# A change to a kernel

A Trainium2 kernel in raw Bass. Each change is traced through the code before it is run; then its result is given, and at the end why.

## The inputs

From the reference program:

~~~python
D_MODEL = 1024
BATCH = 1
SEQ = 512
DEPTH = 1
MIX_WIDTH = 512
RG_BLOCKS = 8
RG_BLOCK = MIX_WIDTH // RG_BLOCKS
RG_C = 8.0
CONV_WIDTH = 4
SB_HEADS = 8
SB_HEAD_DIM = MIX_WIDTH // SB_HEADS
Q_BLOCK = 128
HG_HEADS = 4
HG_KEY_DIM = MIX_WIDTH // HG_HEADS
HG_VAL_DIM = MIX_WIDTH // HG_HEADS
HG_CHUNK = 64
D_FF = 4 * D_MODEL
N_BRANCH = 3
N_NORMS = 4
EPS = 1e-6
LB_FLOOR = 1e-30
IN_WIDTHS = (MIX_WIDTH,) * 8 + (D_MODEL,) * 3
D_IN = 8 * MIX_WIDTH + 3 * D_MODEL
kernel_name = "hybrid_rglru_stickbreak_hgrn2_trunk"
_drawn_inputs = setup_inputs
def setup_inputs(seed: int = 0) -> dict:
    key = jax.random.key(seed)
    ks = jax.random.split(key, 20)
    f32 = jnp.float32
    nrm = lambda k, s: jax.random.normal(k, s, f32)
    x = nrm(ks[0], (BATCH, SEQ, D_MODEL))
    ln_gains = 1.0 + 0.02 * nrm(ks[1], (DEPTH, N_NORMS, D_MODEL))
    w_in = nrm(ks[2], (DEPTH, D_MODEL, D_IN)) * D_MODEL ** -0.5
    conv_w = nrm(ks[3], (DEPTH, CONV_WIDTH, MIX_WIDTH)) * CONV_WIDTH ** -0.5
    conv_b = 0.01 * nrm(ks[4], (DEPTH, MIX_WIDTH))
    rg_w_a = nrm(ks[5], (DEPTH, RG_BLOCKS, RG_BLOCK, RG_BLOCK)) * RG_BLOCK ** -0.5
    rg_b_a = 0.01 * nrm(ks[6], (DEPTH, MIX_WIDTH))
    rg_w_x = nrm(ks[7], (DEPTH, RG_BLOCKS, RG_BLOCK, RG_BLOCK)) * RG_BLOCK ** -0.5
    rg_b_x = 0.01 * nrm(ks[8], (DEPTH, MIX_WIDTH))
    u = jax.random.uniform(ks[9], (DEPTH, MIX_WIDTH), f32, minval=0.9, maxval=0.999)
    p = u ** (1.0 / RG_C)
    rg_lambda = jnp.log(p) - jnp.log1p(-p)
    lb_logits = 0.1 * nrm(ks[10], (DEPTH, MIX_WIDTH))
    hgrn_norm = 1.0 + 0.02 * nrm(ks[11], (DEPTH, HG_VAL_DIM))
    w_branch = nrm(ks[12], (DEPTH, N_BRANCH, MIX_WIDTH, D_MODEL)) * MIX_WIDTH ** -0.5
    w_out = nrm(ks[13], (DEPTH, D_MODEL, D_MODEL)) * D_MODEL ** -0.5
    w_up = nrm(ks[14], (DEPTH, D_MODEL, D_FF)) * D_MODEL ** -0.5
    w_down = nrm(ks[15], (DEPTH, D_FF, D_MODEL)) * D_FF ** -0.5
    return {"x": x, "ln_gains": ln_gains, "w_in": w_in, "conv_w": conv_w, "conv_b": conv_b,
            "rg_w_a": rg_w_a, "rg_b_a": rg_b_a, "rg_w_x": rg_w_x, "rg_b_x": rg_b_x,
            "rg_lambda": rg_lambda, "lb_logits": lb_logits, "hgrn_norm": hgrn_norm,
            "w_branch": w_branch, "w_out": w_out, "w_up": w_up, "w_down": w_down}
def setup_inputs(seed=0):
    import zlib
    import numpy as np
    out = dict(_drawn_inputs(seed))
    spreads = {}
    factors = {}
    for name, (base, spread) in spreads.items():
        noise = np.random.default_rng([zlib.crc32(name.encode()), seed]).standard_normal(out[name].shape)
        drawn = base * np.exp(spread * noise) if base else spread * noise
        out[name] = __import__('jax').numpy.asarray(drawn.astype(out[name].dtype))
    for name, factor in factors.items():
        out[name] = (out[name] * factor).astype(out[name].dtype)
    return out
~~~

## The kernel

This version passes the check below. Parts that the changes do not touch are left out, as marked.

~~~python
from contextlib import ExitStack
import concourse.bass as bass
from concourse import mybir
F32 = mybir.dt.float32
F32R = mybir.dt.float32r
I8 = mybir.dt.int8
ALU = mybir.AluOpType
ACT = mybir.ActivationFunctionType
P = 128
RAW = 4
MRAW = 4
RING = 8
# ... lines 13 to 16 left out
EXP_LN_SET = "natural_log_exp_and_others"
SIGMOID_SET = "sigmoid_and_others"
SILU_SET = "silu_and_others"
SQRT_SET = "sqrt_and_others"
GROUPS = [
# ... lines 22 to 32 left out
G_I, G_RG, G_Q, G_F, G_SQ, G_SK, G_SV = range(7)
# ... lines 34 to 37 left out
G_OUT = (20, 21)
RG_AT = 4 * G_RG
NS = 4 * len(GROUPS)
UNITS = [2 if kind == "br" else 4 for kind, _ in GROUPS]
FIRST_UNIT = [sum(UNITS[:g]) for g in range(len(GROUPS) + 1)]
NU = FIRST_UNIT[-1]
# ... lines 44 to 49 stand in the diff
YC_AT = 64
LEVELS = (32, 16, 8, 4, 2, 1)
# ... lines 52 to 59 stand in the diff
def trunk(nc, x, ln_gains, w_in, conv_w, conv_b, rg_w_a, rg_b_a, rg_w_x, rg_b_x,
          rg_lambda, lb_logits, hgrn_norm, w_branch, w_out, w_up, w_down, out):
    _, S, D = x.shape
    W = conv_b.shape[1]
    FF = w_up.shape[2]
    assert (S, D, W, FF) == (512, 1024, 512, 4096)
# ... lines 66 to 74 left out
    def unit_source(U):
        g = OWNER[U]
        u = U - FIRST_UNIT[g]
        kind, what = GROUPS[g]
# ... lines 79 to 81 left out
    with ExitStack() as ctx:
        def sb(name, shape, dt=F32):
            return ctx.enter_context(nc.sbuf_tensor(name, shape, dt))
        def sem(name):
            return ctx.enter_context(nc.semaphore(name))
# ... lines 87 to 90 left out
        yhi = sb("yhi", [P, 8, 512], F32R)
        ylo = sb("ylo", [P, 8, 512], F32R)
        raw = sb("raw", [P, RAW, 2, 512])
        arena = sb("arena", [P, 18944])
        def at(col, *dims):
            n = 1
            for d in dims:
                n *= d
            ap = arena[:, col:col + n]
            if len(dims) == 2:
                ap = ap.rearrange("p (a b) -> p a b", b=dims[1])
            return ap
        XPW = 515
        rg_xp = at(0, 4, XPW)
        rg_xc = at(14336, 4, 512)
        rg_m = at(8192, 4, 512)
        rg_u = at(10240, 4, 512)
        rg_a = at(16896, 4, 512)
        rg_wa = at(16384, 4, 128)
        rg_wx = at(5632, 4, 128)
        hg_b = at(0, 4, 512)
        hg_k = at(2048, 4, 512)
        hg_q = at(4096, 4, 512)
        hg_v = at(6144, 4, 512)
        lev_q = [at(12288, 512), at(12800, 512)]
        lev_k = [at(13312, 512), at(13824, 512)]
        attn_t = at(14336, 4, 128)
# ... lines 118 to 124 stand in the diff
        stick = [at(12288, 1280), at(13568, 1280)]
        merged = [at(512 * j, 512) for j in range(4)] + [at(14848 + 512 * j, 512) for j in range(4)]
        gates = [at(2048, 4, 512), at(4096, 4, 512), at(4096, 4, 512), at(2048, 4, 512),
                 at(4096, 4, 512), at(8192, 4, 512)]
        hg_g = at(10240, 4, 512)
        br_t = [at(12288, 512), at(13056, 512)]
# ... lines 131 to 151 left out
        scan_keep = sb("scan_keep", [P, 512])
# ... lines 153 to 172 left out
        raw_in = [sem(f"raw_in{i}") for i in range(RAW)]
        mraw_in = [sem(f"mraw_in{i}") for i in range(MRAW)]
        x_in = [sem(f"x_in{i}") for i in range(4)]
        x_again = sem("x_again")
        par_in = sem("par_in")
        gain0_in = sem("gain0_in")
        rgw_in = sem("rgw_in")
        hgain_in = sem("hgain_in")
        gains_in = sem("gains_in")
        out_sent = sem("out_sent")
        w_hi, w_lo = sem("w_hi"), sem("w_lo")
        tile_done = sem("tile_done")
        act_free, dve_free = sem("act_free"), sem("dve_free")
        act_step, dve_step, pool_step = sem("act_step"), sem("dve_step"), sem("pool_step")
        const_ready = sem("const_ready")
        par_t = sem("par_t")
        par_ready = sem("par_ready")
        chan_a, chan_d = sem("chan_a"), sem("chan_d")
        rgw_zero = sem("rgw_zero")
        sq_done, rms_done = sem("sq_done"), sem("rms_done")
# ... lines 193 to 200 stand in the diff
            sem(n) for n in ("q_sig", "f_ln", "f_abs", "f_lse", "f_k", "b_ready"))
        lev_d, lev_e, lev_qe, lev_ke, lev_p, lev_m = (sem(f"lev_{n}") for n in ("d", "e", "qe", "ke", "p", "m"))
        kd_t, kd_ready, kv_done, st_ready, o_done, o_ready = (
            sem(n) for n in ("kd_t", "kd_ready", "kv_done", "st_ready", "o_done", "o_ready"))
        on_a, on_d, g_ready, oc_ready, oc_t, yc_hi, yc_lo = (
            sem(n) for n in ("on_a", "on_d", "g_ready", "oc_ready", "oc_t", "yc_hi", "yc_lo"))
        z_done, sp_ln, sp_ready, sp_masked, suf_done, w_exp, w_ready, av_done, yb_hi, yb_lo = (
            sem(n) for n in ("z_done", "sp_ln", "sp_ready", "sp_masked", "suf_done", "w_exp", "w_ready",
                             "av_done", "yb_hi", "yb_lo"))
        gate_ready, merged_sum, merged_hi, merged_lo = (
            sem(n) for n in ("gate_ready", "merged_sum", "merged_hi", "merged_lo"))
        relu_done, hid_done, hid_hi, hid_lo = (sem(n) for n in ("relu_done", "hid_done", "hid_hi", "hid_lo"))
        sum_zero, y_done = sem("sum_zero"), sem("y_done")
        block = ctx.enter_context(nc.Block())
        def free_count(s):
            mine = (s // 4) in BY_ACT
            n = sum(1 for r in range(s + 1) if ((r // 4) in BY_ACT) == mine)
            return (act_free if mine else dve_free), n
# ... lines 219 to 232 left out
        def _(sp):
# ... lines 234 to 258 left out
            for U in range(RAW, NU):
                if U == FIRST_UNIT[G_GB[1] + 2]:
# ... lines 261 to 282 left out
        def _(pool):
            count = [0]
            def step(ins):
                count[0] += 1
                ins.then_inc(pool_step, 1)
                pool.wait_ge(pool_step, count[0])
# ... lines 289 to 292 left out
            step(g.affine_select(out=ident[:], in_=ident[:], compare_op=ALU.not_equal, fill=1.0, base=0,
                                 pattern=[[-1, P]], channel_multiplier=1))
            g.memset(nones[:], -1.0).then_inc(const_ready, 1)
            step(g.memset(ntri[:], -1.0))
            step(g.affine_select(out=ntri[:], in_=ntri[:], compare_op=ALU.is_ge, fill=0.0, base=0,
# ... lines 298 to 303 stand in the diff
            for l, m in enumerate(LEVELS):
                second = masks[:, l, :].rearrange("p (b two m) -> p b two m", two=2, m=m)[:, :, 1, :]
                nb = P // (2 * m)
                step(g.memset(second, 1))
                step(g.affine_select(out=second, in_=second, compare_op=ALU.is_ge, fill=0.0, base=0,
                                     pattern=[[-2 * m, nb], [0, m]], channel_multiplier=1))
                last = g.affine_select(out=second, in_=second, compare_op=ALU.is_ge, fill=0.0, base=m - 1,
                                       pattern=[[2 * m, nb], [0, m]], channel_multiplier=-1)
                if l < len(LEVELS) - 1:
                    step(last)
# ... lines 314 to 319 stand in the diff
                    r = 2 * p + i
                    if r == 0:
                        continue
                    pool.wait_ge(lev_e, 7 * h + r)
                    if r >= 3:
# ... lines 325 to 328 left out
                    if r == 7:
                        g.tensor_tensor(lev_k[i], hg_k[:, h], lev_q[i], ALU.mult).then_inc(lev_ke, 1)
                    else:
                        first = [halves(b, LEVELS[r - 1])[0] for b in (lev_k[i], hg_k[:, h], lev_q[i])]
                        g.tensor_tensor(*first, ALU.mult).then_inc(lev_ke, 1)
# ... lines 334 to 339 left out
            for s in range(NS):
                kind, what = GROUPS[s // 4]
                if kind == "br" and what[0]:
                    d = 4 * what[1] + s % 4
                    pool.wait_ge(*free_count(s))
                    g.tensor_tensor(merged[d], merged[d], br_t[d % 2], ALU.add).then_inc(merged_sum, 1)
                if RG_AT + 2 <= s < RG_AT + 6:
# ... lines 347 to 356 stand in the diff
                for a in range(8):
                    if s == ATT_S[a]:
                        pool.wait_ge(w_exp, a + 1)
                        causal(stick[a % 2], w_ready)
                for a in range(8):
# ... lines 362 to 367 left out
        def _(act):
            a_ = nc.scalar
            n = {}
            def mark(ins, s):
                n[s.name] = n.get(s.name, 0) + 1
                ins.then_inc(s, 1)
                n["last"] = (s, n[s.name])
            def after():
                act.wait_ge(*n["last"])
            def step(ins):
                mark(ins, act_step)
# ... lines 379 to 388 left out
            def tables(name):
                if loaded[0] != name:
                    a_.preload_act_table_set(name)
                    loaded[0] = name
# ... lines 393 to 398 left out
            def second_mean(t):
                act.wait_ge(mean_ready, t + 1)
                step(a_.activation(sq, x1[:, t], ACT.Square, accum_out=ss[:, t:t + 1]))
                after()
                mean_root(t)
            tables(SQRT_SET)
            act.wait_ge(const_ready, 1)
            for t in range(4):
                act.wait_ge(x_in[t], 16)
                step(a_.activation(xsq, xin[:, t], ACT.Square, accum_out=ss[:, t:t + 1]))
                after()
# ... lines 410 to 416 left out
            def channel_constants():
                act.wait_ge(par_ready, 1)
                tables(EXP_LN_SET)
                step(a_.activation(ca, c_lam, ACT.Abs))
                after()
                step(a_.activation(ca, ca, ACT.Exp, scale=-1.0))
                after()
                mark(a_.activation(ca, ca, ACT.Ln, bias=1.0), chan_a)
                act.wait_ge(chan_d, 2)
                mark(a_.activation(ln1mlb, cb, ACT.Ln, bias=1.0, scale=-1.0), chan_a)
# ... lines 427 to 434 stand in the diff
                if j == 0:
                    act.wait_ge(chan_d, 1)
                act.wait_ge(*r_there)
                mark(a_.activation(rg_m[:, j], rg_a[:, j], ACT.Tanh, scale=c8n[:, j:j + 1]), rg_tanh)
# ... lines 439 to 450 stand in the diff
                if first is not None:
                    act.wait_ge(*a_there)
                    step(a_.activation(a, a, ACT.Exp, scale=-1.0))
                    a_there = n["last"]
                if second is not None:
                    act.wait_ge(*b_there)
                    step(a_.activation(b, b, ACT.Exp, scale=-1.0))
                    b_there = n["last"]
                if first is not None:
                    act.wait_ge(*a_there)
                    mark(a_.activation(a, a, ACT.Ln, bias=1.0), f_ln)
                if second is not None:
                    act.wait_ge(*b_there)
                    mark(a_.activation(b, b, ACT.Ln, bias=1.0), f_lse)
                    mark(a_.activation(hg_k[:, second], hg_k[:, second], ACT.Exp, scale=-1.0,
                                       bias=ln1mlb[:, second:second + 1]), f_k)
            def level_exp(h, p):
                for i in range(2):
# ... lines 469 to 472 left out
                    if r == 7:
                        mark(a_.activation(lev_q[i], lev_q[i], ACT.Exp, scale=-1.0), lev_e)
                    else:
                        first, second = halves(lev_q[i], LEVELS[r - 1])
                        a_.activation(first, first, ACT.Exp, scale=-1.0)
                        mark(a_.activation(second, second, ACT.Exp), lev_e)
                if p == 3:
# ... lines 480 to 482 left out
                    step(a_.activation(dec[:], hg_b[:, h].rearrange("p (c n) -> p c n", n=64)[:, :, 63], ACT.Exp))
                    mark(a_.activation(qb, hg_b[:, h], ACT.Exp), kd_ready)
            for s in range(NS):
                g, j = divmod(s, 4)
                for U in SPLIT_AT[s]:
                    if U < NU:
# ... lines 489 to 499 stand in the diff
                if g == G_Q:
                    tables(SIGMOID_SET)
                    mark(a_.activation(hg_q[:, j], ps, ACT.Sigmoid), q_sig)
                if RG_AT + 2 <= s < RG_AT + 6:
                    rg_sigmoids(s - RG_AT - 2)
                if s == RG_AT + 5:
                    tables(EXP_LN_SET)
                    act.wait_ge(rg_tanh, 4)
                    for j4 in range(4):
                        mark(a_.activation(rg_a[:, j4], rg_a[:, j4], ACT.Exp, scale=c8[:, j4:j4 + 1]), rg_exp)
                if g == G_F:
                    forget_gate(j, j - 1 if j else None)
                if g == G_I:
                    mark(a_.activation(hg_v[:, j], ps, ACT.Copy), act_free)
                    if j == 3:
                        channel_constants()
                if g == G_SQ:
                    act.wait_ge(ya_lo, 1)
                    mark(a_.activation(sb_q[:, j], ps, ACT.Copy, scale=0.125), act_free)
                if g == G_SK:
                    mark(a_.activation(sb_k[:, j], ps, ACT.Copy), act_free)
# ... lines 521 to 528 stand in the diff
                    mark(a_.activation(yhi[:, 0:4], rg_m, ACT.Copy), ya_hi)
                for h, b in enumerate(HG_AT):
                    if s == b + 3:
                        act.wait_ge(kd_t, h + 1)
                        if h:
                            act.wait_ge(kv_done, h)
# ... lines 535 to 542 stand in the diff
                            mark(a_.activation(yhi[:, 4 + a // 2], pyb, ACT.Copy), yb_hi)
# ... lines 544 to 551 stand in the diff
                            act.wait_ge(lev_p, 28)
                            act.wait_ge(kd_t, 4)
                        else:
                            act.wait_ge(o_done, 4)
                        step(a_.activation(buf, pz[:, 0:1280], ACT.Abs))
                        after()
                        step(a_.activation(buf, buf, ACT.Exp, scale=-1.0))
                        after()
# ... lines 560 to 572 stand in the diff
                    act.wait_ge(av_done, 8)
                    for i in range(16):
                        t, h = divmod(i, 4)
                        step(a_.activation(hg_sq, hg_v[:, t, h * P:(h + 1) * P], ACT.Square,
                                           accum_out=hg_ss[:, i:i + 1]))
                        after()
                    tables(SQRT_SET)
                    mark(a_.activation(hg_ss[:], hg_ss[:], ACT.Sqrt, bias=epsb[:], scale=1.0 / P), on_a)
                for t in range(4):
                    if s == YC_AT + t:
                        act.wait_ge(oc_t, t + 1)
                        mark(a_.activation(yhi[:, 0:4, t * P:(t + 1) * P],
                                           pside[:, t % 2].rearrange("p (a b) -> p a b", b=P), ACT.Copy), yc_hi)
                if GROUPS[g][0] == "br" and GROUPS[g][1][0] == 2:
                    d = 4 * GROUPS[g][1][1] + j
                    act.wait_ge(merged_sum, 8 + d + 1)
                    mark(a_.activation(hhi[:, d], merged[d], ACT.Copy), merged_hi)
                if g in G_OUT:
                    half = g - G_OUT[0]
                    if half == 0 and j == 0:
                        act.wait_ge(merged_lo, 8)
                        tables(SQRT_SET)
                    part = o4[:, j, 512 * half:512 * half + 512]
                    mark(a_.activation(part, ps, ACT.Copy), act_free)
                    after()
                    if half == 0:
                        mark(a_.activation(sq[:, 0:512], part, ACT.Square, accum_out=ss_half[:, j:j + 1]), half_sum)
                        after()
                    else:
                        step(a_.activation(sq[:, 0:512], part, ACT.Square, accum_out=ss[:, j:j + 1]))
                        after()
# ... lines 604 to 607 left out
                        else:
                            act.wait_ge(xn_t, 4 + j - 1)
                            round_t(yhi, j - 2, 2 * (j % 2))
            second_mean(2)
            second_mean(3)
            for t in (2, 3):
                act.wait_ge(xn_t, 4 + t + 1)
                round_t(yhi, t, 2 * (t % 2))
            def mlp(f, g):
                for j in range(4):
# ... lines 618 to 627 left out
                    elif f is LAST:
                        half = g - 2
                        act.wait_ge(dve_free, DVE_FREE0 + 8 * (NF - 1) + 4 * half + j + 1)
                        part = o4[:, j, 512 * half:512 * half + 512]
                        if half == 0:
                            mark(a_.activation(sq[:, 0:512], part, ACT.Square, accum_out=ss_half[:, j:j + 1]), half_sum)
                            after()
                        else:
                            step(a_.activation(sq[:, 0:512], part, ACT.Square, accum_out=ss[:, j:j + 1]))
                            after()
# ... lines 638 to 647 left out
        def _(dve):
            v = nc.vector
            n = {}
            def mark(ins, s):
                n[s.name] = n.get(s.name, 0) + 1
                ins.then_inc(s, 1)
                n["last"] = (s, n[s.name])
            def after():
                dve.wait_ge(*n["last"])
            def step(ins):
                mark(ins, dve_step)
            def split_lo(U):
                dve.wait_ge(w_hi, U + 1)
                mark(v.tensor_tensor(wlo[:, U % RING], raw[:, U % RAW], whi[:, U % RING].bitcast(F32), ALU.subtract), w_lo)
            def split_lo_mlp(f, u):
                dve.wait_ge(w_hi, 16 * f + (NU + u + 1))
                v.tensor_tensor(wlo[:, (NU + u) % RING], mraw[:, u % MRAW],
                                whi[:, (NU + u) % RING].bitcast(F32), ALU.subtract).then_inc(w_lo, 1)
            def take(dst, s):
                dve.wait_ge(tile_done, s + 1)
                mark(v.tensor_copy(dst, pmain[:, s % 2]), dve_free)
            def half_to_mean(t, n_sums):
                dve.wait_ge(half_sum, n_sums)
                mark(v.tensor_scalar(ms_half[:, t:t + 1], ss_half[:, t:t + 1], 1.0 / D, EPS, ALU.mult, ALU.add), half_mean)
            def norm_scale(dst, src, t, gain, done):
                step(v.reciprocal(rstd[:, t:t + 1], ss[:, t:t + 1]))
                after()
                mark(v.scalar_tensor_tensor(dst, src, rstd[:, t:t + 1], gain, ALU.mult, ALU.mult), done)
            def rest_t(hi, lo, t, bank):
                src = pside[:, bank:bank + 2, :].rearrange("p a (b n) -> p (a b) n", n=P)
                mark(v.tensor_tensor(lo[:, :, t * P:(t + 1) * P], src, hi[:, :, t * P:(t + 1) * P].bitcast(F32),
                                     ALU.subtract), h_lo)
# ... lines 680 to 692 left out
            def channel_constants():
                dve.wait_ge(par_t, 1)
                mark(v.tensor_copy(par[:], ph[0][:, 0:NPAR]), par_ready)
                after()
                dve.wait_ge(chan_a, 1)
                step(v.tensor_scalar(cb, c_lam, 0.0, None, ALU.min))
                after()
                step(v.tensor_tensor(ca, ca, cb, ALU.subtract))
                after()
                step(v.tensor_scalar(c8n, ca, RG_C, None, ALU.mult))
                mark(v.tensor_scalar(c8, ca, -RG_C, None, ALU.mult), chan_d)
                after()
                step(v.tensor_tensor(cb, c_lb, c_lb, ALU.subtract))
                after()
                step(v.tensor_scalar(cc, cb, 1.0, None, ALU.add))
                after()
                mark(v.tensor_tensor(cb, cc, cc, ALU.subtract), chan_d)
                after()
                mark(v.tensor_scalar(cc, cb, LB_FLOOR, 2.0 ** 50, ALU.max, ALU.mult), chan_d)
                dve.wait_ge(chan_a, 3)
                mark(v.tensor_scalar(lnlb, lnlb, -50.0 * 0.6931471805599453, None, ALU.add), chan_d)
                after()
                mark(v.tensor_tensor(ln_diff, ln1mlb, lnlb, ALU.subtract), chan_d)
                step(v.memset(rg_xp[:, :, 0:3], 0.0))
                after()
# ... lines 718 to 733 stand in the diff
                    if r == 0:
                        continue
                    if 8 * h + r >= 2:
                        prev = 8 * h + r - 2
                        if prev % 8:
                            dve.wait_ge(lev_ke, 7 * (prev // 8) + prev % 8)
                        if prev % 8 not in (0, 7):
                            dve.wait_ge(lev_p, 7 * (prev // 8) + prev % 8 + 1)
                    if r == 7:
                        b64 = hg_b[:, h].rearrange("p (c n) -> p c n", n=64)
                        mark(v.tensor_tensor(lev_q[i].rearrange("p (c n) -> p c n", n=64), b64,
                                             b64[:, :, 63:64].to_broadcast((P, 8, 64)), ALU.subtract), lev_d)
                    else:
                        m = LEVELS[r - 1]
                        bb = hg_b[:, h].rearrange("p (c n) -> p c n", n=2 * m)
                        mark(v.tensor_tensor(lev_q[i].rearrange("p (c n) -> p c n", n=2 * m), bb,
                                             bb[:, :, m - 1:m].to_broadcast((P, S // (2 * m), 2 * m)),
                                             ALU.subtract), lev_d)
                for i in range(2):
# ... lines 753 to 756 left out
                    dst = halves(lev_q[i], LEVELS[r - 1])[1]
                    mark(v.tensor_tensor(dst, halves(hg_q[:, h], LEVELS[r - 1])[1], dst, ALU.mult), lev_qe)
                if p == 3:
                    dve.wait_ge(kd_ready, 2 * h + 1)
                    mark(v.tensor_tensor(qb, hg_q[:, h], qb, ALU.mult), lev_qe)
            def merged_rest(d):
                dve.wait_ge(merged_hi, d + 1)
                mark(v.tensor_tensor(hlo[:, d], merged[d], hhi[:, d].bitcast(F32), ALU.subtract), merged_lo)
            def level_merge(h, p):
                for i in range(2):
# ... lines 767 to 770 left out
                    ps = ph[i].rearrange("p (a b) -> p a b", b=P)
                    if r == 0:
                        if h:
                            dve.wait_ge(kv_done, h)
                        mark(v.tensor_tensor(attn_t, ps, ident[:].unsqueeze(1).to_broadcast((P, 4, P)), ALU.mult), lev_m)
                    else:
                        after()
                        second = [b.rearrange("p t (b two m) -> p t b two m", two=2, m=LEVELS[r - 1])[:, :, :, 1, :]
                                  for b in (attn_t, masks[:, r - 1:r], ps)]
                        second[1] = second[1].to_broadcast((P, 4, P // (2 * LEVELS[r - 1]), LEVELS[r - 1]))
                        mark(v.copy_predicated(*second), lev_m)
            for s in range(NS):
# ... lines 783 to 800 stand in the diff
                if g == G_RG:
                    take(rg_xp[:, j, 3:XPW], s)
                    after()
                    step(v.tensor_scalar(rg_xc[:, j], rg_xp[:, j, 0:512], c_conv(0, j), c_convb[:, j:j + 1],
                                         ALU.mult, ALU.add))
                    for k in range(1, 4):
                        after()
                        ins = v.scalar_tensor_tensor(rg_xc[:, j], rg_xp[:, j, k:k + 512], c_conv(k, j), rg_xc[:, j],
                                                     ALU.mult, ALU.add)
                        mark(ins, rg_conv) if k == 3 else step(ins)
                if g == G_Q:
                    dve.wait_ge(q_sig, j + 1)
                    mark(v.tensor_tensor(hg_q[:, j], ps, hg_q[:, j], ALU.mult), dve_free)
                if g == G_F:
                    if j == 0:
                        dve.wait_ge(const_ready, 2)
# ... lines 817 to 824 stand in the diff
                if s == RG_AT + 8:
                    dve.wait_ge(rg_mult, 1)
                    step(v.memset(rg_m[:, :, 0:1], 1.0))
                    after()
                    step(v.tensor_tensor(rg_u, rg_u, rg_m, ALU.mult))
                    after()
                if s == RG_AT + 9:
                    for j4 in range(4):
                        mark(v.tensor_tensor_scan(rg_m[:, j4], rg_a[:, j4], rg_u[:, j4], 0.0,
                                                  ALU.mult, ALU.add), rg_out)
                for h, b in enumerate(HG_AT):
                    if b <= s < b + 4:
                        level_merge(h, s - b)
                    if s == b + 4:
# ... lines 839 to 841 left out
                        for c in range(7):
                            kv = pside[:, 1 + c % 2, (c // 2) * P:(c // 2 + 1) * P]
                            if c == 0:
                                mark(v.tensor_copy(states[:, 0], kv), st_ready)
                            else:
# ... lines 847 to 853 stand in the diff
                    if g == gg:
                        if gg == G_GA[0] and j in (0, 3):
                            dve.wait_ge(lev_ke, 21 if j == 0 else 28)
                        if gg == G_GC[1] and j == 0:
                            dve.wait_ge(z_done, 8)
# ... lines 859 to 865 left out
                for a in range(8):
                    if s == ATT_S[a] and a % 2:
                        dve.wait_ge(yb_hi, a // 2 + 1)
                        mark(v.tensor_tensor(ylo[:, 4 + a // 2], pyb, yhi[:, 4 + a // 2].bitcast(F32), ALU.subtract), yb_lo)
                for a in range(8):
                    if s == ATT_Z[a]:
                        dve.wait_ge(sp_ln, a + 1)
                        mark(v.scalar_tensor_tensor(stick[a % 2], pz[:, 0:1280], 0.0, stick[a % 2],
                                                    ALU.max, ALU.add), sp_ready)
                if GROUPS[g][0] == "br":
                    branch, half = GROUPS[g][1]
# ... lines 877 to 880 left out
                    if branch == 0:
                        mark(v.tensor_tensor(merged[d], ps, gate, ALU.mult), dve_free)
                    else:
                        if d >= 2 or branch == 2:
                            dve.wait_ge(merged_sum, 8 * (branch - 1) + d - 1)
                        mark(v.tensor_tensor(br_t[d % 2], ps, gate, ALU.mult), dve_free)
                    if branch == 2 and d:
                        merged_rest(d - 1)
                if s == ON_AT + 1:
# ... lines 890 to 892 left out
                    after()
                    for i in range(16):
                        t, h = divmod(i, 4)
                        o = hg_v[:, t, h * P:(h + 1) * P]
                        mark(v.scalar_tensor_tensor(o, o, hg_rstd[:, i:i + 1], hgain, ALU.mult, ALU.mult), on_d)
                if s == 4 * G_G + 3:
                    dve.wait_ge(g_ready, 1)
                    dve.wait_ge(on_d, 16)
                    for t in range(4):
                        mark(v.tensor_tensor(hg_v[:, t], hg_v[:, t], hg_g[:, t], ALU.mult), oc_ready)
                if s == 4 * G_OUT[0]:
                    merged_rest(7)
                for t in range(4):
                    if s == YC_AT + t:
                        dve.wait_ge(yc_hi, t + 1)
                        mark(v.tensor_tensor(ylo[:, 0:4, t * P:(t + 1) * P],
                                             pside[:, t % 2].rearrange("p (a b) -> p a b", b=P),
                                             yhi[:, 0:4, t * P:(t + 1) * P].bitcast(F32), ALU.subtract), yc_lo)
                if g == G_OUT[0]:
                    half_to_mean(j, j + 1)
                if g == G_OUT[1]:
# ... lines 914 to 916 left out
                    if j >= 2:
                        dve.wait_ge(h_hi, 4 + j - 1)
                        rest_t(yhi, ylo, j - 2, 2 * (j % 2))
# ... lines 920 to 924 left out
                    after()
                    mark(v.tensor_tensor(x1[:, j], x1[:, j], o4[:, j], ALU.add), mean_ready)
# ... lines 927 to 929 left out
            for t in (2, 3):
                dve.wait_ge(h_hi, 4 + t + 1)
                rest_t(yhi, ylo, t, 2 * (t % 2))
            def mlp(f, g):
                if g == 2:
                    dve.wait_ge(sum_zero, 1)
                for j in range(4):
# ... lines 937 to 939 left out
                    if g < 2:
# ... lines 941 to 943 left out
                        v.scalar_tensor_tensor(hid[k % 2], mlp_tile(f, k), 0.0, relu[k % 2],
                                               ALU.max, ALU.mult).then_inc(hid_done, 1)
                        dve.wait_ge(hid_hi, 8 * rnd(f) + (k + 1))
                        v.tensor_tensor(hlo[:, k], hid[k % 2], hhi[:, k].bitcast(F32), ALU.subtract).then_inc(hid_lo, 1)
                    else:
# ... lines 949 to 951 left out
                        v.tensor_tensor(part, part, mlp_tile(f, k), ALU.add).then_inc(dve_free, 1)
                        if f is LAST and half == 0:
                            half_to_mean(j, 4 + j + 1)
                        if f is LAST and half == 1:
                            dve.wait_ge(rms_done, 12 + j + 1)
                            step(v.reciprocal(rstd[:, j:j + 1], ss[:, j:j + 1]))
                            after()
                            for c in (slice(0, 512), slice(512, 1024)):
                                step(v.scalar_tensor_tensor(o4[:, j, c], o4[:, j, c], rstd[:, j:j + 1], gain3[:, c],
                                                            ALU.mult, ALU.mult))
                                after()
                                mark(v.tensor_tensor(o4[:, j, c], o4[:, j, c], x1[:, j, c], ALU.add), y_done)
# ... lines 964 to 971 left out
        def _(pe):
# ... lines 973 to 995 left out
            def main(s):
                g, j = divmod(s, 4)
                kind = GROUPS[g][0]
# ... lines 999 to 1002 left out
                y0 = 0 if kind != "br" else (0, 4, 0)[GROUPS[g][1][0]]
                for k in range(nk):
                    if j == 0 and k % 2 == 0:
                        pe.wait_ge(w_lo, FIRST_UNIT[g] + k // 2 + 1)
                    if kind == "out" and s == 4 * G_OUT[0]:
                        pe.wait_ge(merged_lo, k + 1)
                    w = ring(FIRST_UNIT[g], k)
                    if kind in ("feat", "br"):
                        left = tuple(x[:, j * P:(j + 1) * P] for x in w)
                        right = (hhi[:, k], hlo[:, k]) if kind == "feat" else (yhi[:, y0 + k], ylo[:, y0 + k])
# ... lines 1013 to 1019 left out
            def rg_gates(j):
                pe.wait_ge(rg_conv, j + 1)
# ... lines 1022 to 1024 left out
                else:
                    pe.wait_ge(rg_sig, 2 * j)
                mm(ph[0], rg_wa[:, j], rg_xc[:, j], start=True, stop=True)
                mm(ph[1], rg_wx[:, j], rg_xc[:, j], start=True, stop=True).then_inc(rg_gate, 1)
            def levels(h, p):
                for i in range(2):
                    r = 2 * p + i
                    if r == 7:
# ... lines 1033 to 1035 left out
                        transposes(lev_k[1], 0, 4).then_inc(kd_t, 1)
                        continue
                    if r == 0:
                        pe.wait_ge(b_ready, h + 1)
                        pe.wait_ge(f_k, h + 1)
                        pe.wait_ge(*free_count(4 * G_Q + 3))
                        kk, qq = hg_k[:, h], hg_q[:, h]
                    else:
                        pe.wait_ge(lev_ke, 7 * h + r)
                        pe.wait_ge(lev_qe, 7 * h + r)
                        kk, qq = lev_k[i], lev_q[i]
                    if h == 0 and r < 2:
                        pe.wait_ge(rg_sig, 8)
# ... lines 1049 to 1120 left out
            for s in range(NS):
                if s == 4 * 8:
                    pe.wait_ge(ya_lo, 1)
                if GROUPS[s // 4] == ("br", (1, 0)) and s % 4 == 0:
# ... lines 1125 to 1138 left out
                main(s)
                if RG_AT + 2 <= s < RG_AT + 6:
                    rg_gates(s - RG_AT - 2)
                for h, b in enumerate(HG_AT):
                    if s == b + 4:
                        chunk_products(h)
# ... lines 1145 to 1151 stand in the diff
                        att_out(a)
                for a in range(8):
                    if s == ATT_Z[a]:
                        att_z(a)
                for t in range(4):
                    if s == YC_AT + t:
# ... lines 1158 to 1163 left out
            def mlp(f, g):
                for j in range(4):
                    k = 4 * g + j
                    if k in (0, 1):
                        pe.wait_ge(dve_free, 8 * rnd(f) + (DVE_FREE0 - 1 + k))
                    elif k < 10:
                        pe.wait_ge(hid_done, 8 * rnd(f) + (k - 1))
                    else:
                        pe.wait_ge(dve_free, 8 * rnd(f) + (DVE_FREE0 + k - 9))
                    dst = mlp_tile(f, k)
                    for kt in range(8):
# ... lines 1175 to 1179 left out
                        if g < 2:
                            last = product(dst, tuple(x[:, j * P:(j + 1) * P] for x in w),
                                           (yhi[:, kt], ylo[:, kt]), kt, 7)
# ... lines 1183 to 1188 left out
            for half in range(2):
                pe.wait_ge(h_lo, 6 + 2 * half)
                tok = slice(256 * half, 256 * half + 256)
                for j in range(4):
                    for kt in range(8):
                        if half == 0 and j == 0 and kt % 2 == 0:
                            pe.wait_ge(w_lo, NU + kt // 2 + 1)
                        last = product(mlp_tile(0, j)[:, tok], tuple(x[:, j * P:(j + 1) * P] for x in ring(NU, kt)),
                                       (yhi[:, kt, tok], ylo[:, kt, tok]), kt, 7)
# ... lines 1198 to 1209 left out
def kernel(**inputs):
# ... lines 1211 to 1216 left out
    for name in _INS:
        a = _np.ascontiguousarray(inputs[name])
        arrays[f"in_{name}"] = a
        args.append(nc.dram_tensor(f"in_{name}", a.shape, _mybir.dt.from_np(a.dtype), kind="ExternalInput").ap())
    shape = inputs["x"].shape
    args.append(nc.dram_tensor("out_x", shape, _mybir.dt.float32, kind="ExternalOutput").ap())
# ... lines 1223 to 1225 left out
~~~

## The check

Each version is built for the chip and then run in the instruction-level simulator with its race detector on. The run must end, and the outputs must be finite and agree with the reference within bounds. A version can fail by a data race, a semaphore race, a deadlock, NaN or inf, wrong values, a read of memory that it has not written, or a refusal by the build. The simulator fills memory that was never written with NaN and refuses most reads of bytes that still belong to an earlier tile. The race detector takes semaphore waits and drains, with what follows from them, as order. Queue order serves between TensorE's matmuls and transposes, except in the row-tile case below; on another engine it does not order a compute instruction's write after an earlier compute instruction's read, whatever the distance. It also counts as data races, when nothing orders them, two engines on one PSUM bank and 32-partition quadrant, reads included; two matmuls from different row tiles of one tiling mode into one bank and quadrant; and two Pool instructions in which different Q7 cores both read or both write the same 16 partitions, the cores being counted from each operand's start partition. A wait on an engine's compute instruction covers its earlier compute instructions. Most reads of SBUF or PSUM bytes last written under another tensor's name are refused, padding included.

## Change 1, to the kernel above

~~~diff
--- before.py
+++ after.py
@@ -44,6 +44,7 @@
 OWNER = [g for g, n in enumerate(UNITS) for _ in range(n)]
 BY_ACT = {G_I, G_SQ, G_SK, G_SV, *G_OUT}
 HG_AT = [16 + 4 * h for h in range(4)]
+HG_OUT = [21, 25, 29, 34]
 ATT_Z = (33, 36, 38, 40, 43, 45, 47, 49)
 ATT_S = (36, 38, 40, 43, 45, 47, 49, 51)
 ON_AT = 54
@@ -52,8 +53,14 @@
 def split_slots():
     at = [[] for _ in range(NS)]
     for g in range(1, len(GROUPS)):
+        after_branch = UNITS[g] == 4 and UNITS[g - 1] == 2
+        before = UNITS[g] == 2 and UNITS[g + 1] == 4 if g + 1 < len(GROUPS) else False
         for u in range(UNITS[g]):
-            at[4 * (g - 1) + u * 4 // UNITS[g]].append(FIRST_UNIT[g] + u)
+            if after_branch:
+                slot = 4 * (g - 2) + 2 + u if u < 2 else 4 * (g - 1) + u - 2
+            else:
+                slot = 4 * (g - 1) + (u if before else u * 4 // UNITS[g])
+            at[slot].append(FIRST_UNIT[g] + u)
     for u in range(4):
         at[NS - 4 + u].append(NU + u)
     return at
@@ -118,7 +125,7 @@
         qb = at(14848, 512)
         kdt = at(15360, 4, 128)
         states = at(15872, 7, 128)
-        f_t = at(12288, 4, 512)
+        f_t = [lev_q[0], lev_k[0]] * 2
         sb_v = at(16896, 4, 512)
         sb_q = at(8192, 4, 512)
         sb_k = at(10240, 4, 512)
@@ -193,8 +200,8 @@
         mean_ready, half_sum, half_mean = sem("mean_ready"), sem("half_sum"), sem("half_mean")
         gain0_ready = sem("gain0_ready")
         xn_ready, xn_t, h_hi, h_lo = sem("xn_ready"), sem("xn_t"), sem("h_hi"), sem("h_lo")
-        rg_conv, rg_gate, rg_sig, rg_tanh, rg_exp, rg_ix, rg_a2 = (
-            sem(n) for n in ("rg_conv", "rg_gate", "rg_sig", "rg_tanh", "rg_exp", "rg_ix", "rg_a2"))
+        rg_conv, rg_gate, rg_sig, rg_tanh, rg_exp, rg_ix = (
+            sem(n) for n in ("rg_conv", "rg_gate", "rg_sig", "rg_tanh", "rg_exp", "rg_ix"))
         rg_mult2, rg_mult, rg_out, ya_hi, ya_lo = (
             sem(n) for n in ("rg_mult2", "rg_mult", "rg_out", "ya_hi", "ya_lo"))
         q_sig, f_ln, f_abs, f_lse, f_k, b_ready = (
@@ -298,6 +305,7 @@
                                  pattern=[[-1, P]], channel_multiplier=1))
             step(g.memset(scan_keep[:], 1.0))
             g.memset(scan_keep[:].rearrange("p (c n) -> p c n", n=64)[:, :, 0:1], 0.0).then_inc(const_ready, 1)
+            g.memset(lev_k[1], 0.0)
             g.memset(rg_wa, 0.0)
             g.memset(rg_wx, 0.0).then_inc(rgw_zero, 1)
             step(g.memset(masks[:], 0))
@@ -314,6 +322,8 @@
             last.then_inc(const_ready, 1)
             def level_k(h, p):
                 if h == 0 and p == 0:
+                    pool.wait_ge(f_k, 1)
+                if h == 0 and p == 1:
                     pool.wait_ge(f_k, 4)
                     pool.wait_ge(b_ready, 4)
                 for i in range(2):
@@ -347,10 +357,6 @@
                     j = s - RG_AT - 2
                     pool.wait_ge(rg_sig, 2 * j + 2)
                     g.tensor_tensor(rg_u[:, j], rg_u[:, j], rg_xc[:, j], ALU.mult).then_inc(rg_ix, 1)
-                if s == RG_AT + 6:
-                    pool.wait_ge(rg_exp, 4)
-                    pool.wait_ge(rg_ix, 4)
-                    g.tensor_tensor(rg_xc, rg_a, rg_a, ALU.mult).then_inc(rg_a2, 1)
                 for h, b in enumerate(HG_AT):
                     if b <= s < b + 4:
                         level_k(h, s - b)
@@ -427,8 +433,8 @@
                 act.wait_ge(chan_d, 3)
                 mark(a_.activation(lnlb, cc, ACT.Ln), chan_a)
             def rg_sigmoids(j):
+                tables(SIGMOID_SET)
                 act.wait_ge(rg_gate, j + 1)
-                tables(SIGMOID_SET)
                 mark(a_.activation(rg_a[:, j], ph[0], ACT.Sigmoid, bias=c_ba[:, j:j + 1]), rg_sig)
                 r_there = n["last"]
                 mark(a_.activation(rg_u[:, j], ph[1], ACT.Sigmoid, bias=c_bx[:, j:j + 1]), rg_sig)
@@ -439,12 +445,14 @@
             def forget_gate(first, second):
                 tables(EXP_LN_SET)
                 if first is not None:
-                    a = f_t[:, first]
+                    a = f_t[first]
                     act.wait_ge(tile_done, 4 * G_F + first + 1)
+                    if first >= 2:
+                        act.wait_ge(b_ready, first - 1)
                     step(a_.activation(a, pmain[:, first % 2], ACT.Abs))
                     a_there = n["last"]
                 if second is not None:
-                    b = f_t[:, second]
+                    b = f_t[second]
                     act.wait_ge(*free_count(4 * G_F + second))
                     mark(a_.activation(b, hg_b[:, second], ACT.Abs, bias=ln_diff[:, second:second + 1]), f_abs)
                     b_there = n["last"]
@@ -489,11 +497,11 @@
                         split_hi(U)
                     else:
                         split_hi_mlp(0, U - NU)
-                if s == 4 * G_F + 4:
-                    forget_gate(None, 3)
                 for h, b in enumerate(HG_AT):
                     if b <= s < b + 4:
                         level_exp(h, s - b)
+                if s == 4 * G_F + 4:
+                    forget_gate(None, 3)
                 ps = pmain[:, s % 2]
                 if g in BY_ACT or g == G_Q:
                     act.wait_ge(tile_done, s + 1)
@@ -521,8 +529,8 @@
                 if g == G_SV:
                     mark(a_.activation(sb_v[:, j], ps, ACT.Copy), act_free)
                 if s == RG_AT + 7:
+                    tables(SQRT_SET)
                     act.wait_ge(rg_mult2, 2)
-                    tables(SQRT_SET)
                     mark(a_.activation(rg_m, rg_m, ACT.Sqrt), rg_mult)
                 if s == RG_AT + 10:
                     act.wait_ge(rg_out, 4)
@@ -535,8 +543,8 @@
                         mark(a_.activation(kdt, pside[:, 0, :].rearrange("p (a b) -> p a b", b=P), ACT.Copy), kd_ready)
                 for a in range(8):
                     if s == ATT_S[a]:
+                        tables(EXP_LN_SET)
                         act.wait_ge(suf_done, a + 1)
-                        tables(EXP_LN_SET)
                         mark(a_.activation(stick[a % 2], pz[:, 0:1280], ACT.Exp), w_exp)
                         if a % 2:
                             act.wait_ge(av_done, a + 1)
@@ -544,8 +552,8 @@
                 for a in range(8):
                     if s == ATT_Z[a]:
                         buf = stick[a % 2]
+                        tables(EXP_LN_SET)
                         act.wait_ge(z_done, a + 1)
-                        tables(EXP_LN_SET)
                         if a >= 2:
                             act.wait_ge(av_done, a - 1)
                         elif a == 0:
@@ -560,13 +568,13 @@
                         mark(a_.activation(buf, buf, ACT.Ln, bias=1.0), sp_ln)
                 for k, gg in enumerate((*G_GA, *G_GB, *G_GC)):
                     if s == 4 * gg + 3:
+                        tables(SIGMOID_SET)
                         act.wait_ge(dve_free, free_count(s)[1])
                         buf = gates[k]
-                        tables(SIGMOID_SET)
                         mark(a_.activation(buf, buf, ACT.Sigmoid), gate_ready)
                 if s == 4 * G_G + 3:
+                    tables(SILU_SET)
                     act.wait_ge(dve_free, free_count(s)[1])
-                    tables(SILU_SET)
                     mark(a_.activation(hg_g, hg_g, ACT.Silu), g_ready)
                 if s == ON_AT:
                     act.wait_ge(o_ready, 4)
@@ -718,16 +726,16 @@
             def forget_gate_first(h):
                 ps = pmain[:, h % 2]
                 dve.wait_ge(f_ln, h + 1)
-                step(v.scalar_tensor_tensor(hg_b[:, h], ps, 0.0, f_t[:, h], ALU.min, ALU.subtract))
-                mark(v.scalar_tensor_tensor(hg_k[:, h], ps, 0.0, f_t[:, h], ALU.max, ALU.add), dve_free)
+                step(v.scalar_tensor_tensor(hg_b[:, h], ps, 0.0, f_t[h], ALU.min, ALU.subtract))
+                mark(v.scalar_tensor_tensor(hg_k[:, h], ps, 0.0, f_t[h], ALU.max, ALU.add), dve_free)
             def forget_gate_second(h):
                 dve.wait_ge(f_abs, h + 1)
                 step(v.tensor_scalar(hg_b[:, h], hg_b[:, h], ln1mlb[:, h:h + 1], lnlb[:, h:h + 1], ALU.add, ALU.max))
                 after()
                 dve.wait_ge(f_lse, h + 1)
-                step(v.tensor_tensor(f_t[:, h], f_t[:, h], hg_b[:, h], ALU.add))
-                after()
-                mark(v.tensor_tensor_scan(hg_b[:, h], scan_keep[:], f_t[:, h], 0.0, ALU.mult, ALU.add), b_ready)
+                step(v.tensor_tensor(f_t[h], f_t[h], hg_b[:, h], ALU.add))
+                after()
+                mark(v.tensor_tensor_scan(hg_b[:, h], scan_keep[:], f_t[h], 0.0, ALU.mult, ALU.add), b_ready)
             def level_prep(h, p):
                 for i in range(2):
                     r = 2 * p + i
@@ -783,18 +791,19 @@
                 g, j = divmod(s, 4)
                 for U in SPLIT_AT[s]:
                     split_lo(U) if U < NU else split_lo_mlp(0, U - NU)
-                if s == RG_AT + 11:
-                    dve.wait_ge(ya_hi, 1)
-                    mark(v.tensor_tensor(ylo[:, 0:4], rg_m, yhi[:, 0:4].bitcast(F32), ALU.subtract), ya_lo)
-                if s == 4 * G_F + 4:
-                    forget_gate_second(3)
                 for h, b in enumerate(HG_AT):
                     if b <= s < b + 4:
                         if s == HG_AT[0]:
                             dve.wait_ge(*free_count(4 * G_Q + 3))
                             dve.wait_ge(const_ready, 3)
+                            dve.wait_ge(b_ready, 1)
+                        if s == HG_AT[0] + 1:
                             dve.wait_ge(b_ready, 4)
                         level_prep(h, s - b)
+                if s == 4 * G_F + 4:
+                    forget_gate_second(3)
+                    dve.wait_ge(ya_hi, 1)
+                    mark(v.tensor_tensor(ylo[:, 0:4], rg_m, yhi[:, 0:4].bitcast(F32), ALU.subtract), ya_lo)
                 ps = pmain[:, s % 2]
                 if s == 3:
                     channel_constants()
@@ -817,8 +826,11 @@
                     forget_gate_first(j)
                     if j:
                         forget_gate_second(j - 1)
-                if s == RG_AT + 7:
-                    dve.wait_ge(rg_a2, 1)
+                if s == RG_AT + 6:
+                    dve.wait_ge(rg_exp, 4)
+                    dve.wait_ge(rg_ix, 4)
+                    step(v.tensor_tensor(rg_xc, rg_a, rg_a, ALU.mult))
+                    after()
                     mark(v.scalar_tensor_tensor(rg_m, rg_xc, 1.0, rg_m, ALU.add, ALU.mult), rg_mult2)
                     after()
                     mark(v.tensor_scalar(rg_m, rg_m, 0.0, None, ALU.max), rg_mult2)
@@ -847,7 +859,7 @@
                                 after()
                                 mark(v.scalar_tensor_tensor(states[:, c], states[:, c - 1], dec[:, c:c + 1], kv,
                                                             ALU.mult, ALU.add), st_ready)
-                    if s == b + 5:
+                    if s == HG_OUT[h]:
                         dve.wait_ge(o_done, h + 1)
                         mark(v.tensor_copy(hg_v[:, :, h * P:(h + 1) * P], pyb.rearrange("p (a b) -> p a b", b=P)), o_ready)
                 for k, gg in enumerate((*G_GA, *G_GB, *G_GC)):
@@ -1145,7 +1157,7 @@
                 for h, b in enumerate(HG_AT):
                     if b <= s < b + 4:
                         levels(h, s - b)
-                    if s == b + 5:
+                    if s == HG_OUT[h]:
                         state_products(h)
                 for a in range(8):
                     if s == ATT_S[a]:
~~~

### Trace

1. Hunks in order.
- `HG_OUT = [21, 25, 29, 34]` is new.
- `split_slots` re-times weight units around "br" groups.
- `f_t` becomes `[lev_q[0], lev_k[0]] * 2` (columns 12288 and 13312).
- `rg_a2` is dropped.
- Pool zeroes `lev_k[1]`, splits its level waits, and loses the `rg_a` square.
- ACT moves `tables(...)` ahead of waits, adds a `b_ready` wait, and runs `level_exp` before `forget_gate(None, 3)`.
- DVE runs `level_prep` before `forget_gate_second(3)`, moves the `ya_lo` subtraction from slot 15 to 16, and takes over the square at slot 10.
- DVE and PE use `HG_OUT[h]` for the state output.

2. Split order. With a four-unit group g after a two-unit one, units 0 and 1 go to slots 4(g-2)+2 and +3, units 2 and 3 to 4(g-1) and +1. The preceding br group holds 4(g-2) and +1, so U still rises with the slot. For g=20: the br group 19 gets 72 and 73, group 20 gets 74 to 77, group 21 gets 80 to 83, the MLP 84 onward.

3. Can an early split wait for a ring slot not yet consumed? RING is 8. For sizes 4, 2, 4 at g-2, g-1, g, the unit U=F[g] reuses F[g-3] or later within g-3. At slot 4(g-2)+2, group g-3 has ended. Units 2 and 3 at 4(g-1) reuse F[g-2] and F[g-2]+1, and group g-2 ended at slot 4(g-2)+3. With two br groups in front, the reused units lie in g-3. No unit of a running group is overwritten. The exact `split_hi` wait and the SP wait at `FIRST_UNIT[G_GB[1] + 2]` are left out; nothing printed makes a cycle.

4. `f_t` sharing. Tiles 0 and 2 share 12288; tiles 1 and 3 share 13312. ACT at slot 14 calls `forget_gate(2, 1)` and meets `act.wait_ge(b_ready, first - 1)`, value 1. `b_ready` 1 comes from the scan of h=0 at DVE slot 13, the last reader of `f_t[0]`. At slot 15, first=3 waits for 2, the scan of h=1 at DVE slot 14. That scan needs `f_lse` 2 from ACT slot 14, already issued. No cycle, and each reuse follows its last reader. Within one call the two tiles differ: 2 and 1, or 3 and 2.

5. Slot 16. DVE waits `b_ready` 1, then `level_prep(0, 0)` skips r=0 and writes only `lev_q[1]` for r=1. That is column 12800, no longer part of `f_t`. ACT `level_exp(0, 0)` answers `lev_d` 1, then does `forget_gate(None, 3)`; DVE then does `forget_gate_second(3)`. Both engines swapped the same pair, so neither waits on a later item of the other.

6. Slot 17. r=2 writes `lev_q[0]`, tile 2 of `f_t`. DVE now waits `b_ready` 4 at `HG_AT[0] + 1`, covering the scans of h=2 and h=3. Pool at p=1 waits `f_k` 4 and `b_ready` 4 before writing `lev_k[0]`. Pool at p=0 reads `hg_k[:, 0]` behind `f_k` 1 and `lev_q[1]` behind `lev_e`. Closed.

7. `lev_k[1]`. The old fourth `f_t` tile filled these columns; now r=1 writes only first halves (32 of each 64). PE reads the whole operand, so NaN in the rest would matter. `g.memset(lev_k[1], 0.0)` fills it, and later `pool_step` waits, after newer Pool instructions, order it before the first-half write. PE's `lev_ke` wait covers both. `lev_k[0]` is wholly written by `f_t[1]` and `f_t[3]`. Whether an early buffer in lines 131 to 151 shares 13824 to 14336 is not visible; a need for the zero fill suggests those columns had no earlier writer.

8. The moved square. DVE slot 10 waits `rg_exp` 4 and `rg_ix` 4. The first follows ACT's sigmoids (after PE `rg_gate` 4) and its `rg_tanh` wait, so PE has read `rg_xc` and `rg_m` is ready. The second ends Pool's reads of `rg_xc` and writes of `rg_u`, which slot 12 also needs. `step` then `after()` orders the square before its use. Producers sit at slot 9, so no cycle. No remaining printed line mentions `rg_a2`.

9. `ya_lo` at slot 16. ACT waits `ya_lo` 1 in G_SQ before `sb_q` overwrites `rg_m`. That wait comes after ACT's `forget_gate(None, 3)`, which DVE needs first, and `ya_hi` comes from ACT slot 14. PE waits for it at slot 32. No cycle.

10. Table loads. Each moved `tables` call still has no activation between it and its own function, so no wrong set is active.

11. Head 3 output at 34. DVE and PE move together; `o_done` 4 is made at PE slot 34, and ACT's `a == 1` wait falls at 36. `att_out(0)` at 36 still follows in PE order. `merged[4]`, over `qb`, belongs to a second br half; group 8 is named in the PE wait at slot 32, so that half lies past 34.

12. Does `att_z(0)` at 33 now overrun something state_products used to guard? ACT writes `stick[0]` (12288 to 13568) after `lev_p` 28 and `kd_t` 4; `attn_t`, `qb` and `states` lie outside it. In PSUM, DVE reads `pside` banks 1 and 2 for the states at slot 32. If `pz` shares those banks, PE needs `st_ready` before `att_z(0)`. The allocation of `pz` and the waits of `att_z` are left out. The Trainium skill's PSUM page makes overlapping engine accesses to one bank and quadrant an error, so this is the main open risk, without a printed proof.

13. Weighing. No printed line yields a certain fault. The riskiest new access with visible lines is the reuse of `f_t` tiles, closed by `act.wait_ge(b_ready, first - 1)`. The remaining possible fault is a PSUM race at `att_z(0)`, resting on left-out lines. The forecast is a pass.

Verdict before the run: it passes the check (chance of passing: 66 in 100).

### Result

The version passed the check.

## Why change 1 passed

A near version read memory that it had not written, or went out of bounds:

~~~text
RuntimeError: Attempt to read data for sbuf tensor arena (id: 13) accessed memory that's partially uninitialized
~~~

From that version to this one (the hunks that bear on the fault; 9 others are left out):

~~~diff
--- before.py
+++ after.py
@@ -299,4 +306,5 @@
             step(g.memset(scan_keep[:], 1.0))
             g.memset(scan_keep[:].rearrange("p (c n) -> p c n", n=64)[:, :, 0:1], 0.0).then_inc(const_ready, 1)
+            g.memset(lev_k[1], 0.0)
             g.memset(rg_wa, 0.0)
             g.memset(rg_wx, 0.0).then_inc(rgw_zero, 1)
~~~

The easiest place to break was `lev_k[1]`, columns 13824 to 14335 of `arena`. In the kernel before the change, `f_t = at(12288, 4, 512)` put its fourth tile there, so the forget gate filled every column. `f_t = [lev_q[0], lev_k[0]] * 2` removes that writer.

At r=1 Pool multiplies only `first` halves, 32 columns of each 64, while the PE takes `kk`, which is `lev_k[i]`, whole. `g.memset(lev_k[1], 0.0)` writes the other 32 first. The later `step(...)` calls wait on `pool_step`, and by the check's statement such a wait covers earlier Pool instructions; `pe.wait_ge(lev_ke, 7 * h + r)` orders the read.

The near version lacked that memset, and its message names `arena` and "partially uninitialized". The one differing hunk printed adds a write to `arena`; the nine others are left out as not bearing on the fault. The message names no instruction, so the r=1 level product is the likely reader. The deciding rule, no read of unwritten memory, comes from the check and the message.

The level masks keep key rows from 2mb to 2mb+m-1, so the unwritten halves likely feed only discarded products on a chip (matmul operands not printed; not run).

The other three buffers stay covered: `lev_k[0]` is filled by `f_t[1]` and `f_t[3]`, and `level_prep` writes all of `lev_q[0]` and `lev_q[1]`.

The trace in hindsight. The forecast was right. Step 7 decided it: it named the lost fourth `f_t` tile, the half write at r=1 and the memset that replaces the writer. 

Steps 3, 11 and 12 rested partly on left-out lines: the `split_hi` wait and group order, the place of the second br half, and the `pz` allocation with the waits of `att_z`. The pass settles, for the simulator, that no race or deadlock arises there. Step 7's guess that the columns "had no earlier writer" is supported by the near version's refusal, which shows that without the memset some `arena` columns were read unwritten.

To carry over. When a scratch buffer is moved off columns that a later half-written buffer occupies, check who now writes the remaining columns before the first whole read.
